# A change to a kernel

A Trainium2 kernel in Tile for eight cores. Each change is traced through the code before it is run; then its result is given, and at the end why.

## The inputs

From the reference program:

~~~python
D_MODEL = 1024
BATCH = 1
SEQ = 2048
DEPTH = 1
D_MIX = D_MODEL
MLSTM_HEADS = 4
MLSTM_DH = (D_MIX // 2) // MLSTM_HEADS
MLSTM_W = MLSTM_HEADS * MLSTM_DH
GLA_HEADS = 4
GLA_DV = (D_MIX // 2) // GLA_HEADS
GLA_DK = GLA_DV // 2
GLA_WV = GLA_HEADS * GLA_DV
GLA_WK = GLA_HEADS * GLA_DK
GLA_GATE_RANK = 16
GLA_GATE_NORM = 16.0
CONV_WIDTH = 4
MLSTM_CHUNK = 128
GLA_CHUNK = 64
D_PROJ = 4 * MLSTM_W + 2 * MLSTM_HEADS + 2 * GLA_WK + 2 * GLA_WV + GLA_GATE_RANK
N_GROUPS = 4
EXPERTS_PER_GROUP = 8
N_EXPERTS = N_GROUPS * EXPERTS_PER_GROUP
TOP_K = 2
D_EXPERT = D_MODEL // 2
MOE_BLOCK = 256
EPS = 1e-6
kernel_name = 'hymba_mlstm_gla_hmoe'
_drawn_inputs = setup_float32
def setup_float32(seed: int = 0) -> dict:
    key = jax.random.key(0)
    ks = jax.random.split(key, 20)
    f32 = jnp.float32
    nrm = lambda k, shape, scale: jax.random.normal(k, shape, f32) * scale
    x = jax.random.normal(ks[0], (BATCH, SEQ, D_MODEL), f32)
    norm_mix = 1.0 + nrm(ks[1], (DEPTH, D_MODEL), 0.02)
    w_in = nrm(ks[2], (DEPTH, D_MODEL, D_PROJ), D_MODEL ** -0.5)
    conv_w = nrm(ks[3], (DEPTH, CONV_WIDTH, 2 * MLSTM_W), CONV_WIDTH ** -0.5)
    conv_b = nrm(ks[4], (DEPTH, 2 * MLSTM_W), 0.02)
    i_bias = nrm(ks[5], (DEPTH, MLSTM_HEADS), 0.1)
    f_bias = jnp.linspace(3.0, 6.0, MLSTM_HEADS, dtype=f32)[None, :] + nrm(ks[6], (DEPTH, MLSTM_HEADS), 0.1)
    b_mlstm_gate = jnp.concatenate([i_bias, f_bias], axis=-1)
    w_gla_gate = nrm(ks[7], (DEPTH, GLA_GATE_RANK, GLA_WK), GLA_GATE_RANK ** -0.5)
    b_gla_gate = nrm(ks[8], (DEPTH, GLA_WK), 0.1)
    head_norm = 1.0 + nrm(ks[9], (DEPTH, D_MIX), 0.02)
    w_out = nrm(ks[10], (DEPTH, D_MIX, D_MODEL), D_MIX ** -0.5)
    norm_ffn = 1.0 + nrm(ks[11], (DEPTH, D_MODEL), 0.02)
    w_group = nrm(ks[12], (DEPTH, D_MODEL, N_GROUPS), D_MODEL ** -0.5)
    b_group = nrm(ks[13], (DEPTH, N_GROUPS), 0.01)
    w_expert = nrm(ks[14], (DEPTH, D_MODEL, N_EXPERTS), D_MODEL ** -0.5)
    b_expert = nrm(ks[15], (DEPTH, N_EXPERTS), 0.01)
    w_gu = nrm(ks[16], (DEPTH, N_EXPERTS, D_MODEL, 2 * D_EXPERT), D_MODEL ** -0.5)
    w_down = nrm(ks[17], (DEPTH, N_EXPERTS, D_EXPERT, D_MODEL), D_EXPERT ** -0.5)
    norm_final = 1.0 + nrm(ks[18], (D_MODEL,), 0.02)
    return {'x': x, 'norm_mix': norm_mix, 'w_in': w_in, 'conv_w': conv_w, 'conv_b': conv_b,
            'b_mlstm_gate': b_mlstm_gate, 'w_gla_gate': w_gla_gate, 'b_gla_gate': b_gla_gate,
            'head_norm': head_norm, 'w_out': w_out, 'norm_ffn': norm_ffn, 'w_group': w_group,
            'b_group': b_group, 'w_expert': w_expert, 'b_expert': b_expert, 'w_gu': w_gu,
            'w_down': w_down, 'norm_final': norm_final}
def setup_float32(seed=0):
    import zlib
    import numpy as np
    out = dict(_drawn_inputs(seed))
    spreads = {}
    factors = {'conv_b': 3.605,
     'head_norm': 2.688,
     'b_group': 22.474,
     'b_expert': 15.99,
     'norm_final': 8.417,
     'norm_ffn': 3.207}
    for name, (base, spread) in spreads.items():
        noise = np.random.default_rng([zlib.crc32(name.encode()), seed]).standard_normal(out[name].shape)
        drawn = base * np.exp(spread * noise) if base else spread * noise
        out[name] = jnp.asarray(drawn.astype(out[name].dtype))
    for name, factor in factors.items():
        out[name] = (out[name] * factor).astype(out[name].dtype)
    return out
def setup_inputs():
    return {k: jnp.asarray(v).astype(jnp.bfloat16) for k, v in setup_float32(0).items()}
~~~

## The kernel

This version passes the check below. Parts that the changes do not touch are left out, as marked.

~~~python
from contextlib import ExitStack
import ml_dtypes
import numpy as np
import concourse.bass as bass
import concourse.tile as tile
from concourse import mybir
from concourse.replica_groups import get_cc_xor_peer_info
BF = mybir.dt.bfloat16
F32 = mybir.dt.float32
I32 = mybir.dt.int32
ACT = mybir.ActivationFunctionType
OP = mybir.AluOpType
AX = mybir.AxisListType
GROUPS = [list(range(8))]
EPS = 1e-6
KS = 128 ** -0.5
SEG = [(h * 129, 129) for h in range(4)] + [(516, 128), (644, 128)]
STW = 772
def input_shard_spec():
    return {}
def _const(nc, name, arr):
    return nc.inline_tensor(np.ascontiguousarray(arr), name=name)
def kernel(tc, ins, outs, dbg=None):
    nc = tc.nc
    sync, act, vec, pool, pe = nc.sync, nc.scalar, nc.vector, nc.gpsimd, nc.tensor
# ... lines 26 to 28 left out
    cp = es.enter_context(tc.sbuf_pool(name="const", bufs=1))
    pp = es.enter_context(tc.psum_pool(name="ps", bufs=1))
    def ps_mm(shape, name, dtype=F32):
        return pp.tile(shape, dtype, tag="mm", bufs=4, name=name)
    def ps_tp(shape, name, dtype=BF):
        return pp.tile(shape, dtype, tag="tp", bufs=2, name=name)
    def ps_sm(shape, name, dtype=F32):
        return pp.tile(shape, dtype, tag="sm", bufs=2, name=name)
    pid = nc.partition_id()
# ... lines 38 to 52 left out
    for c in range(8):
# ... lines 54 to 63 left out
        pt[c, :, 48:80] = np.tile(2048.0 * np.arange(4) - 8192.0, 8)
    ptd = _const(nc, "ptd", pt)
    cbt = cp.tile([128, 768], BF, name="cbt")
    cht = cp.tile([4, 512], F32, name="cht")
    ptt = cp.tile([128, 128], F32, name="ptt")
    identf = cp.tile([128, 128], F32, name="identf")
    ident, negm, ustrict, ones_b, iota_b, causal = (cbt[:, i * 128:(i + 1) * 128] for i in range(6))
    mask_lt, onehot, pidpos = ptt[:, 0:8], ptt[:, 8:16], ptt[:, 16:17]
    p_col, dumt, tabc0, tabc1, rowblk, ecode = ptt[:, 17:18], ptt[:, 108:120], ptt[:, 20:30], ptt[:, 80:90], ptt[:, 32:48], ptt[:, 48:80]
    tabp0, novt = ptt[:, 90:92], ptt[:, 92:96]
    def selneg(h):
        return cht[:, h * 128:(h + 1) * 128]
    def rsqrt(pool_, x, n, name, it=3):
        P = x.shape[0]
        y = pool_.tile([P, n], F32, name=name + "_y")
        t = pool_.tile([P, n], F32, name=name + "_t")
        vec.tensor_scalar(t[:].bitcast(I32), x.bitcast(I32), 1, None, OP.logical_shift_right)
        vec.tensor_scalar(y[:].bitcast(I32), t[:].bitcast(I32), -1.0, 1597463007.0, OP.mult, OP.add)
        for _ in range(it):
            vec.tensor_tensor(t[:], y[:], y[:], OP.mult)
            vec.scalar_tensor_tensor(t[:], t[:], -0.5, x, OP.mult, OP.mult)
            vec.scalar_tensor_tensor(y[:], t[:], 1.5, y[:], OP.add, OP.mult)
        return y
    x = ins["x"]
    xt = cp.tile([128, 2, 1024], BF, name="xt")
    ap_ = ExitStack()
    pw = ap_.enter_context(tc.sbuf_pool(name="phW", bufs=1, side="right"))
    ap2 = ExitStack()
    pa = ap2.enter_context(tc.sbuf_pool(name="phA", bufs=1, side="right"))
    w_in = ins["w_in"]
    gmix = pa.tile([128, 1024], BF, tag="gb", name="gmix")
    act.dma_start(gmix[:], ins["norm_mix"][0:1, :].to_broadcast([128, 1024]))
    act.dma_start(cbt[:], cbd[:, :])
    wg = pw.tile([128, 8, 96], BF, name="wg", offset=98624)
    vec.memset(wg[:], 0.0)
    for b in range(2):
        sync.dma_start(xt[:, b, :], x[0, bass.ds(pid * 256 + b * 128, 128), :])
    xh = pw.tile([128, 1024], BF, name="xh", offset=102208)[0:3, :]
    sync.dma_start(xh, x[0, bass.ds((pid * 256 + 2045) % 2048, 3), :])
    sync.dma_start(ptt[:], ptd[bass.ds(pid, 1), :, :].rearrange("o p c -> (o p) c"))
    for (c0, n, o) in ((2048, 4, 0), (2052, 4, 32), (3592, 16, 64)):
        act.dma_start(wg[:, :, o:o + n], w_in[0, :, c0:c0 + n].rearrange("(k p) c -> p k c", p=128))
    prm = pa.tile([50, 128], BF, name="prm")
    act.dma_start(prm[0:32, :], ins["conv_w"][0].rearrange("i (b p) -> (i b) p", p=128))
    act.dma_start(prm[32:40, :], ins["conv_b"][0].rearrange("(b p) -> b p", p=128))
    act.dma_start(prm[40:42, :], ins["b_gla_gate"][0].rearrange("(b p) -> b p", p=128))
    act.dma_start(prm[42:50, :], ins["norm_ffn"][0].rearrange("(b p) -> b p", p=128))
    bg = pa.tile([36, 1], BF, name="bg")
    sync.dma_start(bg[0:4, :], ins["b_mlstm_gate"][0, 0:4].unsqueeze(1))
    sync.dma_start(bg[32:36, :], ins["b_mlstm_gate"][0, 4:8].unsqueeze(1))
    wgate_b = pa.tile([16, 256], BF, name="wgate_b")
    sync.dma_start(wgate_b[:], ins["w_gla_gate"][0])
    sync.dma_start(cht[:], chd[:, :])
    woff = dict(wqkg=0, wkm=8192, wqm=16384, wvm=24704, wvg=32896, wom=41088, wzg=49280)
    def load_w(name, c0, n, gate=None):
        t = pw.tile([128, 8, n], BF, name=name, offset=woff[name])
        if gate is not None:
            vec.tensor_copy(t[0:1, 0, 0:1], gate)
        sync.dma_start(t[:], w_in[0, :, c0:c0 + n].rearrange("(k p) c -> p k c", p=128))
        return t
    wkm = load_w("wkm", 512, 512)
    wqm = load_w("wqm", 0, 512)
# ... lines 126 to 128 left out
    hn = pa.tile([128, 1024], BF, tag="gb", name="hn")
    sync.dma_start(hn[:], ins["head_norm"][0:1, :].to_broadcast([128, 1024]))
    gffn = pa.tile([128, 1024], BF, name="gffn")
    sync.dma_start(gffn[:], ins["norm_ffn"][0:1, :].to_broadcast([128, 1024]))
    wr_b = cp.tile([128, 8, 36], BF, name="wr_b")
    pool.dma_start(wr_b[:, :, 0:4], ins["w_group"][0].rearrange("(k p) c -> p k c", p=128))
    pool.dma_start(wr_b[:, :, 4:36], ins["w_expert"][0].rearrange("(k p) c -> p k c", p=128))
    rb = cp.tile([128, 36], BF, name="rb")
    pool.dma_start(rb[:, 0:4], ins["b_group"][0:1, :].to_broadcast([128, 4]))
    pool.dma_start(rb[:, 4:36], ins["b_expert"][0:1, :].to_broadcast([128, 32]))
    Xd = nc.dram_tensor("Xd", [2048, 1024], BF)
    Yd = nc.dram_tensor("Yd", [3584, 1024], BF)
    zt = cp.tile([128, 256], BF, name="zt")
    pool.memset(zt[:], 0.0)
    wgu, wdn = [None] * 4, [None] * 4
    def load_gu(e, p_, gate=None, **kw):
        wgu[e] = p_.tile([128, 8, 1024], BF, name=f"wgu{e}", **kw)
        if gate is not None:
            (pool if gate.dtype == BF else vec).tensor_copy(wgu[e][0:1, 0, 0:1], gate)
        sync.dma_start(wgu[e][:], ins["w_gu"][0, bass.ds(pid + 8 * e, 1)].rearrange("o (k p) c -> p (o k) c", p=128))
    def load_dn(e, p_, gate=None, **kw):
        wdn[e] = p_.tile([128, 4, 1024], BF, name=f"wdn{e}", **kw)
        if gate is not None:
            (pool if gate.dtype == BF else vec).tensor_copy(wdn[e][0:1, 0, 0:1], gate)
        sync.dma_start(wdn[e][:], ins["w_down"][0, bass.ds(pid + 8 * e, 1)].rearrange("o (k p) c -> p (o k) c", p=128))
    vec.tensor_copy(identf[:], ident)
    pr_ps = ps_tp([128, 50], "pr_ps")
    pe.transpose(pr_ps[:], prm[:], ident[0:50, 0:50])
    prc = cp.tile([128, 50], F32, name="prc")
    vec.tensor_copy(prc[:], pr_ps[:])
    bgf = pa.tile([36, 1], F32, name="bgf")
    vec.tensor_copy(bgf[0:4, :], bg[0:4, :])
    vec.tensor_scalar(bgf[32:36, :], bg[32:36, :], -1.0, None, OP.mult)
    nbgla = pa.tile([128, 2], F32, name="nbgla")
    vec.tensor_scalar(nbgla[:], prc[:, 40:42], -1.0, None, OP.mult)
    wgate = pw.tile([16, 256], F32, name="wgate", offset=101184)
    vec.tensor_copy(wgate[:], wgate_b[:])
    wr = cp.tile([128, 8, 36], F32, name="wr")
    vec.tensor_tensor(wr[:], wr_b[:], prc[:, 42:50].unsqueeze(2).to_broadcast([128, 8, 36]), OP.mult)
    xT = [pw.tile([128, 8, 260], BF, name=f"xT{i}", offset=73920 + 4160 * i) for i in range(2)]
    ssx = pa.tile([128, 3], F32, name="ssx")
    vec.memset(ssx[:], 1.0)
    scr = pa.tile([128, 1024], BF, tag="jk", name="scr")
    act.activation(scr[:], xt[:, 0, :], ACT.Square, accum_out=ssx[:, 0:1])
    scv = pa.tile([128, 1024], F32, tag="f1k", bufs=2, name="scv")
    vec.scalar_tensor_tensor(scv[:], xt[:, 1, :], 1.0, xt[:, 1, :], OP.mult, OP.mult, accum_out=ssx[:, 1:2])
    act.activation(scr[0:3, :], xh, ACT.Square, accum_out=ssx[0:3, 2:3])
    vec.tensor_scalar(ssx[:], ssx[:], 1.0 / 1024, EPS, OP.mult, OP.add)
    rsx = rsqrt(pa, ssx[:], 3, "rsx")
    vec.tensor_tensor(rsx[:, 2:3], rsx[:, 2:3], pidpos, OP.mult)
    for b in range(3):
        P = 128 if b < 2 else 3
        src = xt[:, b, :] if b < 2 else xh
        xn = pa.tile([128, 1024], F32, tag="f1k", bufs=2, name="xn")
        xs = [pa.tile([128, 1024], BF, tag=f"xs{i}", bufs=1, name=f"xs{i}") for i in range(2)]
        vec.scalar_tensor_tensor(xn[0:P, :], src, rsx[0:P, b:b + 1], gmix[0:P, :], OP.mult, OP.mult)
        act.copy(xs[0][0:P, :], xn[0:P, :])
        vec.tensor_tensor(xs[1][0:P, :], xn[0:P, :], xs[0][0:P, :], OP.subtract)
        for i in range(2):
            W = 128 if b < 2 else 4
            tp = ps_tp([128, 8, W], "xtp")
            for k in range(8):
                pe.transpose(tp[:, k, 0:P], xs[i][0:P, k * 128:(k + 1) * 128], ident[0:P, 0:P])
            o0 = 3 + 128 * b if b < 2 else 0
            if i == 0:
                act.copy(xT[i][:, :, o0:o0 + P], tp[:, :, 0:P])
            else:
                vec.tensor_copy(xT[i][:, :, o0:o0 + P], tp[:, :, 0:P])
    def proj_T(ps, w, c0, M, n0, n1):
        for i in range(2):
            for k in range(8):
                pe.matmul(ps, lhsT=w[:, k, c0:c0 + M], rhs=xT[i][:, k, n0:n1],
                          start=(i == 0 and k == 0), stop=(i == 1 and k == 7))
    def proj_tok(ps, w, b):
        for i in range(2):
            for k in range(8):
                pe.matmul(ps, lhsT=xT[i][:, k, 3 + 128 * b:131 + 128 * b], rhs=w[:, k, :],
                          start=(i == 0 and k == 0), stop=(i == 1 and k == 7))
    psg = ps_mm([96, 256], "psg")
    proj_T(psg[:], wg, 0, 96, 3, 259)
    rgT = pw.tile([16, 256], F32, name="rgT", offset=100160)
    act.copy(rgT[:], psg[64:80, :])
    cs = pa.tile([4, 256], F32, name="cs")
    spf = pa.tile([128, 256], F32, tag="t256", bufs=2, name="spf")[0:4, :]
    act.activation(spf, psg[32:36, :], ACT.Softplus, bias=bgf[32:36, :], scale=-1.0)
    vec.tensor_tensor_scan(cs[:], spf, spf, 0.0, OP.add, OP.bypass)
    gt = pa.tile([128, 256], F32, name="gt")
# ... lines 216 to 218 left out
    p1 = pa.tile([128, 4], F32, name="p1")
# ... lines 220 to 222 left out
    Pc = pw.tile([128, 2, 256], F32, name="Pc", offset=96576)
    for pr in range(2):
        psl = ps_mm([128, 256], "psl")
        pe.matmul(psl[:], lhsT=wgate[:, pr * 128:(pr + 1) * 128], rhs=rgT[:], start=True, stop=True)
        sp = pa.tile([128, 256], F32, tag="t256", bufs=2, name="sp")
# ... lines 228 to 230 left out
    r1 = pa.tile([128, 8, 4], F32, name="r1")
# ... lines 232 to 234 left out
        cc.wait_inc(rv, n, acquire=[r1[:]])
# ... lines 236 to 238 left out
    w_out = pw.tile([128, 8, 1024], BF, name="w_out", offset=24704)
# ... lines 240 to 243 left out
    mmv = pa.tile([4, 8], F32, name="mmv")
    Gc = pa.tile([4, 8], F32, name="Gc")
    zz = pa.tile([4, 8], F32, name="zz")
    j8 = pa.tile([128, 8], F32, name="j8")
    m_in = pa.tile([4, 1], F32, name="m_in")
    zc = pa.tile([4, 1], F32, name="zc")
# ... lines 250 to 260 left out
    wB = pa.tile([128, 6, 8], F32, name="wB")
    vec.tensor_scalar(wB[:, 0:4, :], wBp[:], -1.0, None, OP.mult)
    PG = pa.tile([128, 2, 8], F32, name="PG")
    PGc = pa.tile([128, 2], F32, name="PGc")
# ... lines 265 to 270 left out
    Mr = pa.tile([4, 256], F32, name="Mr")
    vec.tensor_tensor_scan(Mr[:], arow, arow, m_in[:], OP.max, OP.bypass)
    tmpr = pa.tile([128, 256], F32, tag="t256", bufs=2, name="tmpr")[0:4, :]
# ... lines 274 to 276 left out
    nMe = pa.tile([4, 1], F32, name="nMe")
    vec.tensor_scalar(nMe[:], Mr[:, 255:256], -1.0, None, OP.mult)
    act.activation(gt[96:100, :], arow, ACT.Exp, bias=nMe[:])
    gT = pa.tile([128, 2, 4, 4], F32, name="gT")
# ... lines 281 to 284 left out
    aT, betaT, enT, wsT = (gT[:, :, i, :] for i in range(4))
    dbg("aT", aT)
    qkT = pw.tile([128, 8, 256], F32, name="qkT", offset=57472)
    for cbk in (4, 5, 6, 7, 0, 1, 2, 3):
# ... lines 289 to 291 left out
        u = pa.tile([128, 259], F32, tag="u", bufs=2, name="u")
        act.copy(u[:], psu[:])
        c = pa.tile([128, 256], F32, tag="t256", bufs=2, name="c")
# ... lines 295 to 299 left out
    qe = pw.tile([128, 2, 256], F32, name="qe", offset=87360)
    q0 = pw.tile([128, 2, 256], F32, name="q0", offset=89408)
    q2 = pw.tile([128, 2, 128], F32, name="q2", offset=95552)
    ke = pw.tile([128, 2, 256], F32, name="ke", offset=91456)
    kd = pw.tile([128, 2, 256], F32, name="kd", offset=93504)
    sc16 = pa.tile([128, 2, 2], F32, name="sc16")
# ... lines 306 to 308 left out
    nsc16 = pa.tile([128, 2, 2], F32, name="nsc16")
    vec.tensor_scalar(nsc16[:], sc16[:], -1.0, None, OP.mult)
    for pr in range(2):
        d = pa.tile([128, 256], F32, tag="t256", bufs=2, name="d")
# ... lines 313 to 316 left out
        E = pw.tile([128, 5, 256], F32, name="E", offset=82240)
# ... lines 318 to 333 left out
    v1 = pw.tile([128, 2, 4, 129], F32, name="v1", offset=65664)
    vec.memset(v1[:, :, :, 128:129], 1.0)
    vg = pw.tile([128, 2, 512], F32, name="vg", offset=69792)
    for b in range(2):
        psv = ps_mm([128, 512], "psv")
# ... lines 339 to 341 left out
        psv = ps_mm([128, 512], "psv")
        proj_tok(psv[:], wvg, b)
        act.copy(vg[:, b, :], psv[:])
    st = pa.tile([128, STW], F32, tag="st", name="st")
    for h in range(4):
        psC = ps_mm([128, 129], "psC")
        for b in range(2):
            kt = ps_sm([128, 128], "kt")
            pe.transpose(kt[:], qkT[:, 4 + h, b * 128:(b + 1) * 128], identf)
            kw = pa.tile([128, 128], F32, tag="kw", bufs=3, name="kw")
# ... lines 352 to 354 left out
    S0 = pa.tile([128, 2, 128], F32, name="S0")
    dec = pa.tile([128, 2], F32, name="dec")
# ... lines 357 to 359 left out
    for pr in range(2):
        for b in range(2):
            kt = ps_sm([128, 128], "kt")
            pe.transpose(kt[:], kd[:, pr, b * 128:(b + 1) * 128], identf)
            kk = pa.tile([128, 128], F32, tag="kw", bufs=3, name="kk")
# ... lines 365 to 376 left out
    r2 = pw.tile([128, 8, STW], F32, name="r2", offset=0)
# ... lines 378 to 380 left out
        cc.wait_inc(rv, n, acquire=[r2[:]])
    nm = pa.tile([128, 2, 4, 129], F32, name="nm")
    ng = pa.tile([128, 2, 4, 128], F32, name="ng")
    g1 = pa.tile([128, 2, 1024], F32, name="g1")
    Cin = pa.tile([128, STW], F32, tag="st", name="Cin")
    h_ = cp.tile([128, 2, 1024], F32, name="h_")
    ssh = cp.tile([128, 2], F32, name="ssh")
    rsh = cp.tile([128, 2], F32, name="rsh")
    lg = cp.tile([128, 2, 36], F32, name="lg")
    wdr = [cp.tile([128, 8, 4], F32, name=f"wdr{c}") for c in range(2)]
    wd = [cp.tile([128, 8, 4], F32, name=f"wd{c}") for c in range(2)]
    m01 = [cp.tile([128, 32], BF, name=f"m01_{c}") for c in range(2)]
    cm = [cp.tile([128, 8, 4], F32, name=f"cm{c}") for c in range(2)]
    ohl = [cp.tile([128, 8, 128], BF, name=f"ohl{c}") for c in range(2)]
    vb = [cp.tile([128, 8, 5], BF, name=f"vb{c}") for c in range(2)]
    lf = [cp.tile([128, 2, 8], F32, name=f"lf{c}") for c in range(2)]
    base = cp.tile([128, 4], F32, name="base")
    carry = {}
    def intra_m(c):
        s = slice(c * 128, (c + 1) * 128)
        for h in range(4):
            psN = ps_sm([128, 129], "psN")
            for sc in range(c + 1):
                psD = ps_mm([128, 2, 128], "psD")
                pe.matmul(psD[:, 0, :], lhsT=selneg(h), rhs=Mr[:, s], start=True, stop=(sc != c))
                if sc == c:
                    pe.matmul(psD[:, 0, :], lhsT=ident, rhs=negm, start=False, stop=True)
                Dt = pa.tile([128, 128], F32, tag="Dt", bufs=3, name="Dt")
                act.activation(Dt[:], psD[:, 0, :], ACT.Exp, bias=aT[:, sc, h:h + 1])
                pe.matmul(psD[:, 1, :], lhsT=qkT[:, 4 + h, sc * 128:(sc + 1) * 128], rhs=qkT[:, h, s], start=True, stop=True)
                St = pa.tile([128, 128], F32, tag="St", bufs=4, name="St")
                vec.scalar_tensor_tensor(St[:], psD[:, 1, :], KS, Dt[:], OP.mult, OP.mult)
                pe.matmul(psN[:], lhsT=St[:], rhs=v1[:, sc, h, :], start=(sc == 0), stop=(sc == c))
            act.copy(nm[:, c, h, :], psN[:])
    def intra_g(c):
        s = slice(c * 128, (c + 1) * 128)
        for gh in range(4):
            pr, r0 = gh // 2, (gh % 2) * 64
            psA = ps_mm([128, 128], "psA")
            pe.matmul(psA[:], lhsT=ke[r0:r0 + 64, pr, s], rhs=qe[r0:r0 + 64, pr, s], start=True, stop=True)
            At = pa.tile([128, 128], F32, tag="At", bufs=2, name="At")
            vec.tensor_tensor(At[:], psA[:], causal, OP.mult)
            psN = ps_sm([128, 128], "psG")
            pe.matmul(psN[:], lhsT=At[:], rhs=vg[:, c, gh * 128:(gh + 1) * 128], start=True, stop=(c == 0))
            if c == 1:
                pe.matmul(psN[:], lhsT=q2[r0:r0 + 64, pr, :], rhs=S0[r0:r0 + 64, pr, :], start=False, stop=True)
            act.copy(ng[:, c, gh, :], psN[:])
    def gates(c, gi):
        psv = ps_mm([128, 512], "psv")
        proj_tok(psv[:], (wom, wzg)[gi], c)
        gg = g1[:, c, gi * 512:(gi + 1) * 512]
        act.activation(gg, psv[:], ACT.Sigmoid if gi == 0 else ACT.Silu)
        vec.tensor_tensor(gg, gg, hn[:, gi * 512:(gi + 1) * 512], OP.mult)
    def inter(c):
        for h in range(4):
            psI = ps_mm([128, 129], "psI")
            pe.matmul(psI[:], lhsT=qkT[:, h, c * 128:(c + 1) * 128], rhs=Cin[:, h * 129:(h + 1) * 129], start=True, stop=True)
            vec.scalar_tensor_tensor(nm[:, c, h, :], psI[:], betaT[:, c, h:h + 1], nm[:, c, h, :], OP.mult, OP.add)
        for q in range(2):
            psI = ps_mm([128, 2, 128], "psIg")
            r0 = q * 64
            for pr in range(2):
                pe.matmul(psI[:, pr, :], lhsT=q0[r0:r0 + 64, pr, c * 128:(c + 1) * 128],
                          rhs=Cin[r0:r0 + 64, 516 + pr * 128:516 + (pr + 1) * 128], start=True, stop=True)
            ngq = ng[:, c, :, :].rearrange("p (pr q) v -> p pr q v", q=2)[:, :, q, :]
            vec.tensor_tensor(ngq, ngq, psI[:], OP.add)
    def head_norm(c):
        sq = pa.tile([128, 8, 128], F32, tag="f1k", bufs=2, name="sq")
        act.activation(sq[:, 0:4, :], nm[:, c, :, 0:128], ACT.Square)
        act.activation(sq[:, 4:8, :], ng[:, c, :, :], ACT.Square)
        ms = pa.tile([128, 8], F32, tag="ms", bufs=2, name="ms")
        vec.tensor_reduce(ms[:], sq[:], AX.X, OP.add)
        rr = pa.tile([128, 8], F32, tag="rr", bufs=2, name="rr")
        vec.memset(rr[:, 4:8], 1.0)
        vec.scalar_tensor_tensor(rr[:, 0:4], nm[:, c, :, 128], -1.0, nm[:, c, :, 128], OP.mult, OP.max)
        vec.tensor_tensor(rr[:, 0:4], rr[:, 0:4], enT[:, c, :], OP.max)
        vec.reciprocal(rr[:, 0:4], rr[:, 0:4])
        vec.scalar_tensor_tensor(ms[:], ms[:], 1.0 / 128, rr[:], OP.mult, OP.mult)
        vec.tensor_tensor(ms[:], ms[:], rr[:], OP.mult)
        vec.tensor_scalar(ms[:], ms[:], EPS, None, OP.add)
        rs = rsqrt(pa, ms[:], 8, f"hn{c}")
        vec.tensor_tensor(rs[:], rs[:], rr[:], OP.mult)
        return rs
    def gated(c, half, rs):
        y = pa.tile([128, 512], F32, tag="y", bufs=2, name="y")
        for u in range(4):
            src = nm[:, c, u, 0:128] if half == 0 else ng[:, c, u, :]
            vec.scalar_tensor_tensor(y[:, u * 128:(u + 1) * 128], src, rs[:, half * 4 + u:half * 4 + u + 1],
                                     g1[:, c, half * 512 + u * 128:half * 512 + (u + 1) * 128], OP.mult, OP.mult)
        ys = [pa.tile([128, 512], BF, tag=f"ys{i}", bufs=2, name=f"ys{i}") for i in range(2)]
        act.copy(ys[0][:], y[:])
        vec.tensor_tensor(ys[1][:], y[:], ys[0][:], OP.subtract)
        yT = [pw.tile([128, 4, 128], BF, name=f"yT{i}", offset=98624 + 4096 * c + 2048 * half + 1024 * i) for i in range(2)]
        for i in range(2):
            tp = ps_tp([128, 4, 128], "ytp")
            for k in range(4):
                pe.transpose(tp[:, k, :], ys[i][:, k * 128:(k + 1) * 128], ident)
            if i == 0:
                act.copy(yT[i][:], tp[:])
            else:
                vec.tensor_copy(yT[i][:], tp[:])
        return yT
    def out_proj(pso, half, yT):
        for nn in range(2):
            for i in range(2):
                for k in range(4):
                    pe.matmul(pso[nn][:], lhsT=yT[i][:, k, :], rhs=w_out[:, half * 4 + k, nn * 512:(nn + 1) * 512],
                              start=(half == 0 and i == 0 and k == 0), stop=(half == 1 and i == 1 and k == 3))
    def residual(c, pso):
        for nn in range(2):
            vec.tensor_tensor(h_[:, c, nn * 512:(nn + 1) * 512], pso[nn][:], xt[:, c, nn * 512:(nn + 1) * 512], OP.add)
    def router(c):
        scr2 = pa.tile([128, 1024], BF, tag="jk", name="scr2")
        act.activation(scr2[:], h_[:, c, :], ACT.Square, accum_out=ssh[:, c:c + 1])
        sv = pa.tile([128, 1], F32, tag="sv", bufs=2, name="sv")
        vec.tensor_scalar(sv[:], ssh[:, c:c + 1], 1.0 / 1024, EPS, OP.mult, OP.add)
        rv_ = rsqrt(pa, sv[:], 1, f"rsh{c}", 2)
        vec.tensor_copy(rsh[:, c:c + 1], rv_[:])
        hT = pw.tile([128, 8, 128], F32, name="hT", offset=98624 + 4096 * c)
        for half in range(2):
            tp = ps_mm([128, 4, 128], "htp")
            for k in range(4):
                kk = half * 4 + k
                pe.transpose(tp[:, k, :], h_[:, c, kk * 128:(kk + 1) * 128], identf[:])
            (act.copy if half == 0 else vec.tensor_copy)(hT[:, half * 4:half * 4 + 4, :], tp[:])
        psl = ps_sm([128, 36], "pslg")
        for k in range(8):
            pe.matmul(psl[:], lhsT=hT[:, k, :], rhs=wr[:, k, :], start=(k == 0), stop=(k == 7))
        l = lg[:, c, :]
        vec.scalar_tensor_tensor(l, psl[:], rsh[:, c:c + 1], rb[:], OP.mult, OP.add)
        def t_(n, name):
            return pa.tile([128, n], F32, tag=name, bufs=2, name=name)
        gm, ge, oh4, oc4, gex, gs = t_(1, "gm"), t_(4, "ge"), t_(4, "oh4"), t_(4, "oc4"), t_(4, "gex"), t_(1, "gs")
        vec.tensor_reduce(gm[:], l[:, 0:4], AX.X, OP.max)
        vec.tensor_scalar(ge[:], l[:, 0:4], gm[:], None, OP.subtract)
        act.activation(gex[:], ge[:], ACT.Exp, accum_out=gs[:])
        vec.tensor_scalar(oh4[:], ge[:], 0.0, None, OP.is_ge)
        vec.tensor_tensor_scan(oc4[:], oh4[:], oh4[:], 0.0, OP.add, OP.bypass)
        vec.tensor_tensor(oh4[:], oh4[:], oc4[:], OP.mult)
        vec.tensor_scalar(oh4[:], oh4[:], 1.0, -1.0, OP.is_equal, OP.add)
        em, t8, sel, sec, ee, es_ = t_(32, "em"), t_(8, "t8"), t_(32, "sel"), t_(32, "sec"), t_(32, "ee"), t_(1, "es_")
        vec.scalar_tensor_tensor(em[:].rearrange("p (g e) -> p g e", e=8), oh4[:].unsqueeze(2).to_broadcast([128, 4, 8]), 1e30,
                                 l[:, 4:36].rearrange("p (g e) -> p g e", e=8), OP.mult, OP.add)
        vec.max(t8[:], em[:])
        vec.tensor_scalar(ee[:], em[:], t8[:, 0:1], None, OP.subtract)
        act.activation(ee[:], ee[:], ACT.Exp)
        vec.tensor_scalar(sel[:], em[:], t8[:, 1:2], None, OP.is_ge)
        vec.tensor_tensor_scan(sec[:], sel[:], sel[:], 0.0, OP.add, OP.bypass)
        vec.scalar_tensor_tensor(sel[:], sec[:], 2.0, sel[:], OP.is_le, OP.mult)
        vec.scalar_tensor_tensor(ee[:], ee[:], 1.0, sel[:], OP.mult, OP.mult, accum_out=es_[:])
        vec.tensor_tensor(es_[:], es_[:], gs[:], OP.mult)
        vec.reciprocal(es_[:], es_[:])
        vec.tensor_scalar(wd[c][:].rearrange("p s g -> p g s"), ee[:].rearrange("p (g s) -> p g s", g=4), es_[:], None, OP.mult)
    def send(c, cc):
        sx = cc.sems
        n0 = cc.remote_dma_broadcast_einops(wdr[c][:], wd[c][:], remote_sem=sx[0], rearrange="R p S e -> S p R e")
        vec.scalar_tensor_tensor(xt[:, c, :], h_[:, c, :], rsh[:, c:c + 1], gffn[:], OP.mult, OP.mult)
        n1 = cc.remote_dma_broadcast_einops(Xd[c * 1024:(c + 1) * 1024, :].rearrange("(r p) f -> p r f", p=128),
                                            xt[:, c, :], remote_sem=sx[1], repeat="R p f -> S p R f")
        cc.wait_inc(sx[0], n0, acquire=[wdr[c][:]])
        cc.wait_inc(sx[1], n1, acquire=[Xd[c * 1024:(c + 1) * 1024, :]])
    def codes(c):
        def t_(shape, name, dt=F32):
            return cp.tile(shape, dt, tag=name, bufs=1, name=name)
        vec.tensor_scalar(m01[c][:], wdr[c][:].rearrange("p k e -> p (k e)"), 0.0, None, OP.is_gt)
        m3 = m01[c][:].rearrange("p (k e) -> p k e", e=4)
        for e in range(4):
            vec.tensor_tensor_scan(cm[c][:, :, e], m3[:, :, e], m3[:, :, e], 0.0, OP.add, OP.bypass)
        cmx = t_([128, 32], "cmx", BF)
        vec.tensor_tensor(cmx[:], cm[c][:].rearrange("p k e -> p (k e)"), m01[c][:], OP.subtract)
        pos = ps_sm([128, 32], "pos")
        pe.matmul(pos[:], lhsT=ustrict, rhs=m01[c][:], start=True, stop=False)
        pe.matmul(pos[:], lhsT=ones_b, rhs=cmx[:], start=False, stop=True)
        slot = t_([128, 32], "slot")
        vec.tensor_tensor(slot[:], pos[:], ecode[:, 0:32], OP.add)
        if c == 1:
            vec.tensor_tensor(slot[:].rearrange("p (k e) -> p k e", e=4), slot[:].rearrange("p (k e) -> p k e", e=4),
                              base[:].unsqueeze(1).to_broadcast([128, 8, 4]), OP.add)
        vec.tensor_tensor(slot[:], slot[:], m01[c][:], OP.mult)
        code = t_([128, 8], "code")
        vec.tensor_reduce(code[:], slot[:].rearrange("p (k e) -> p k e", e=4), AX.X, OP.add)
        ci = t_([128, 8], "ci", I32)
        vec.tensor_scalar(ci[:], code[:], 8192.0, None, OP.add)
        li = t_([128, 2, 8], "li", I32)
        vec.tensor_scalar(li[:, 0, :], ci[:], 127, None, OP.bitwise_and)
        vec.tensor_scalar(li[:, 1, :], ci[:], 7, None, OP.logical_shift_right)
        vec.tensor_copy(lf[c][:], li[:])
        for k in range(8):
            vec.tensor_scalar(ohl[c][:, k, :], iota_b, lf[c][:, 0, k:k + 1], None, OP.is_equal)
        wt = t_([128, 8], "wt")
        vec.tensor_reduce(wt[:], wdr[c][:], AX.X, OP.add)
        vec.tensor_copy(vb[c][:, :, 2], wt[:])
        vec.tensor_tensor(vb[c][:, :, 3], wt[:], vb[c][:, :, 2], OP.subtract)
        tot = ps_sm([128, 4], "tot")
        totb = t_([128, 4], "totb", BF)
        vec.tensor_copy(totb[:], cm[c][:, 7, :])
        pe.matmul(tot[:], lhsT=ones_b, rhs=totb[:], start=True, stop=True)
        if c == 0:
            vec.tensor_copy(base[:, 0:2], tot[:, 0:2])
            vec.tensor_scalar(base[:, 2:4], tot[:, 2:4], 128.0, 0.0, OP.subtract, OP.max)
        else:
            carry["n"] = t_([128, 4], "nov")
            vec.tensor_tensor(carry["n"][:], tot[:], base[:], OP.add)
    def block_info(parts, nb, d0, p_, sfx):
        inf = ps_sm([128, nb, 5], "inf")
        for pi, (c, tab) in enumerate(parts):
            ohh = p_.tile([128, 8, nb], BF, name="ohh" + sfx, tag=f"ohh{pi}" + sfx, bufs=1)
            vec.tensor_tensor(ohh[:], lf[c][:, 1, :].unsqueeze(2).to_broadcast([128, 8, nb]),
                              tab.unsqueeze(1).to_broadcast([128, 8, nb]), OP.is_equal)
            rhs = p_.tile([128, 8, nb, 5], BF, name="rhs" + sfx, tag=f"rhs{pi}" + sfx, bufs=1)
            vec.tensor_tensor(rhs[:], vb[c][:].unsqueeze(2).to_broadcast([128, 8, nb, 5]),
                              ohh[:].unsqueeze(3).to_broadcast([128, 8, nb, 5]), OP.mult)
            for k in range(8):
                pe.matmul(inf[:], lhsT=ohl[c][:, k, :], rhs=rhs[:, k, :, :],
                          start=(pi == 0 and k == 0), stop=(pi == len(parts) - 1 and k == 7))
        inv = p_.tile([128, nb, 5], F32, name="inv" + sfx)
        vec.tensor_copy(inv[:], inf[:])
        t = p_.tile([128, 3, nb], F32, name="tinf" + sfx)
        ix = p_.tile([128, 2, nb], I32, name="ix" + sfx)
        vec.scalar_tensor_tensor(t[:, 0, :], inv[:, :, 0], 128.0, inv[:, :, 1], OP.mult, OP.add)
        vec.tensor_copy(ix[:, 0, :], t[:, 0, :])
        vec.tensor_scalar(t[:, 1, :], inv[:, :, 4], -1.0, 1.0, OP.mult, OP.add)
        vec.tensor_tensor(t[:, 1, :], t[:, 1, :], dumt[:, d0:d0 + nb], OP.mult)
        vec.tensor_tensor(t[:, 1, :], t[:, 1, :], t[:, 0, :], OP.add)
        vec.tensor_copy(ix[:, 1, :], t[:, 1, :])
        vec.tensor_tensor(t[:, 2, :], inv[:, :, 2], inv[:, :, 3], OP.add)
        return ix, t
    for c in range(2):
        vec.tensor_copy(vb[c][:, :, 0], rowblk[:, c * 8:c * 8 + 8])
        vec.tensor_copy(vb[c][:, :, 1], p_col.to_broadcast([128, 8]))
        vec.memset(vb[c][:, :, 4], 1.0)
    intra_m(0)
    intra_g(0)
    gates(0, 0)
    gates(0, 1)
    intra_m(1)
    for r in range(7):
        for pr in range(2):
            o = 516 + pr * 128
            act.activation(Cin[:, o:o + 128] if r == 0 else r2[:, r, o:o + 128], r2[:, r, o:o + 128],
                           ACT.Copy, scale=wB[:, 4 + pr, r:r + 1])
        if r:
            pool.tensor_tensor(Cin[:, 516:772], Cin[:, 516:772], r2[:, r, 516:772], OP.add)
    for si, (o, n) in enumerate(SEG[0:4]):
        for r in range(7):
            wcol = wB[:, si, r:r + 1]
            if r == 0:
                vec.tensor_scalar(Cin[:, o:o + n], r2[:, r, o:o + n], wcol, None, OP.mult)
            else:
                vec.scalar_tensor_tensor(Cin[:, o:o + n], r2[:, r, o:o + n], wcol, Cin[:, o:o + n], OP.mult, OP.add)
    load_gu(2, pw, offset=0)
    load_dn(2, pw, offset=16384)
    inter(0)
    rs0 = head_norm(0)
    pso = [ps_mm([128, 512], "pso") for _ in range(2)]
    intra_g(1)
    inter(1)
    rs1 = head_norm(1)
    for half in range(2):
        out_proj(pso, half, gated(0, half, rs0))
    residual(0, pso)
    load_gu(3, pw, offset=57472)
    load_dn(3, pw, offset=82240)
    with tc.collective(replica_groups=GROUPS, shared_outs=[wdr[0][:], Xd[0:1024, :]], sems=2) as cc:
        router(0)
        send(0, cc)
    for gi in range(2):
        gates(1, gi)
    pso = [ps_mm([128, 512], "pso") for _ in range(2)]
    out_proj(pso, 0, gated(1, 0, rs1))
    yTb = gated(1, 1, rs1)
    codes(0)
    gate = wdr[0][0:1, 0, 0:1]
    load_gu(0, pw, offset=41088, gate=gate)
    load_dn(0, pw, offset=73920, gate=gate)
    out_proj(pso, 1, yTb)
    residual(1, pso)
    dbg("h_", h_[:])
    ix0, t0 = block_info([(0, tabp0)], 2, 0, cp, "0")
    with tc.collective(replica_groups=GROUPS, shared_outs=[wdr[1][:], Xd[1024:2048, :]], sems=2) as cc:
        router(1)
        send(1, cc)
    ap2.close()
    eb = ExitStack()
    pb = eb.enter_context(tc.sbuf_pool(name="phB", bufs=1, side="right", reuse_waits="tile"))
    gfin = pb.tile([128, 1024], BF, name="gfin")
    yy_last = [None]
    scat = []
    cnt = [0]
    def gather(dst, ix, b, src):
        pool.indirect_dma_start(out=dst, out_offset=None, in_=src,
                                in_offset=bass.IndirectOffsetOnAxis(ap=ix[:, 0, b:b + 1], axis=0))
    def fetch(ix, bs, src, p_=None, sfx=""):
        xgs = []
        for b in bs:
            if p_ is None:
                xg = pw.tile([128, 1024], BF, name="xg", offset=82240 + 8192 + 2048 * (cnt[0] % 4))
                cnt[0] += 1
            else:
                xg = p_.tile([128, 1024], BF, tag="xg" + sfx, bufs=1, name="xg")
            gather(xg[:], ix, b, src)
            xgs.append(xg)
        return xgs
    def expert(e, xgs, ix, t, bs, p_, sfx, bufs, scat=None):
        n = len(bs)
        W = 128 * n
        xgT = p_.tile([128, 8, W], BF, tag=f"xgT{n}" + sfx, bufs=bufs, name="xgT")
        for hf in range(n):
            tp = ps_tp([128, 8, 128], "gtp2")
            for k in range(8):
                pe.transpose(tp[:, k, :], xgs[hf][:, k * 128:(k + 1) * 128], ident)
            (act.copy if (e + hf) % 2 == 0 else vec.tensor_copy)(xgT[:, :, hf * 128:(hf + 1) * 128], tp[:])
        aT_ = p_.tile([128, 4, W], BF, tag=f"actT{n}" + sfx, bufs=bufs, name="actT")
        fs = 2 // n
        for f2 in range(4 // fs):
            psg_ = ps_mm([128, 2, fs, W], "psgu")
            for gu in range(2):
                for fi in range(fs):
                    f0 = gu * 512 + (f2 * fs + fi) * 128
                    for k in range(8):
                        pe.matmul(psg_[:, gu, fi, :], lhsT=wgu[e][:, k, f0:f0 + 128], rhs=xgT[:, k, :],
                                  start=(k == 0), stop=(k == 7))
            sg = p_.tile([128, fs, W], F32, tag=f"sg{n}" + sfx, bufs=bufs, name="sg")
            act.activation(sg[:], psg_[:, 0, :, :], ACT.Silu)
            vec.tensor_tensor(aT_[:, f2 * fs:(f2 + 1) * fs, :], sg[:], psg_[:, 1, :, :], OP.mult)
        for hf, b in enumerate(bs):
            yy = p_.tile([128, 1024], BF, tag="yy" + sfx, bufs=bufs, name="yy")
            for nn in range(2):
                psd = ps_mm([128, 512], "psd")
                for fb in range(4):
                    pe.matmul(psd[:], lhsT=aT_[:, fb, hf * 128:(hf + 1) * 128], rhs=wdn[e][:, fb, nn * 512:(nn + 1) * 512],
                              start=(fb == 0), stop=(fb == 3))
                if nn == 0:
                    act.activation(yy[:, 0:512], psd[:], ACT.Copy, scale=t[:, 2, b:b + 1])
                else:
                    vec.tensor_scalar(yy[:, 512:1024], psd[:], t[:, 2, b:b + 1], None, OP.mult)
            si_ = pool.indirect_dma_start(out=Yd[:, :], out_offset=bass.IndirectOffsetOnAxis(ap=ix[:, 1, b:b + 1], axis=0),
                                          in_=yy[:], in_offset=None)
            if scat is not None:
                yy_last[0] = yy
                for other in scat:
                    tc.declare_no_dep(si_.ins, other.ins, reason="a token has at most one slot on a core")
                scat.append(si_)
    xx = [fetch(ix0, [i], Xd[0:1024, :]) for i in range(2)]
    gate = xx[1][0][0:1, 0:1]
    load_gu(1, pw, offset=24704, gate=gate)
    load_dn(1, pb, gate=gate)
    sync.dma_start(gfin[:], ins["norm_final"][:].unsqueeze(0).to_broadcast([128, 1024]))
    for i in range(2):
        expert(2 + i, xx[i], ix0, t0, [i], cp, "", 2, scat)
    codes(1)
    ix1, t1 = block_info([(0, tabc0), (1, tabc1)], 10, 2, pb, "1")
    nv = pb.tile([128, 5], F32, name="nv")
    vec.tensor_tensor(nv[:, 0:4], carry["n"][:], novt, OP.subtract)
    vec.tensor_scalar(nv[:, 0:4], nv[:, 0:4], 0.0, None, OP.max)
    nvi = pb.tile([128, 5], I32, name="nvi")
    vec.tensor_reduce(nv[:, 4:5], nv[:, 0:4], AX.X, OP.max)
    vec.tensor_copy(nvi[:], nv[:])
    vec.tensor_scalar(nvi[:], nvi[:], 7, None, OP.logical_shift_right)
    plan = [(0, [0, 1]), (1, [2, 3]), (2, [4]), (3, [5])]
    xx = [fetch(ix1, bs, Xd[:, :]) for e, bs in plan]
    for (e, bs), xg in zip(plan, xx):
        expert(e, xg, ix1, t1, bs, pb if len(bs) == 2 else cp, "", 2 if len(bs) == 1 else 1, scat)
    yr = [pb.tile([128, 8, 1024], BF, name=f"yr{c}") for c in range(2)]
    rov = nc.values_load(nvi[0:1, 4:5], min_val=0, max_val=15)
    with tc.If(rov > 0):
        for e in range(4):
            rove = nc.values_load(nvi[0:1, e:e + 1], min_val=0, max_val=15)
            with tc.If(rove > 0):
                expert(e, fetch(ix1, [6 + e], Xd[:, :], pb, "o"), ix1, t1, [6 + e], pb, "o", 1)
                with tc.If(rove > 1):
                    tabs = pb.tile([128, 2], F32, name=f"tabs{e}")
                    vec.tensor_scalar(tabs[:, 0:1], tabc0[:, 6 + e:7 + e], 1.0, None, OP.add)
                    vec.tensor_scalar(tabs[:, 1:2], tabc1[:, 6 + e:7 + e], 1.0, None, OP.add)
                    with tc.For_i(1, rove, 1):
                        ixo, to = block_info([(0, tabs[:, 0:1]), (1, tabs[:, 1:2])], 1, 0, pb, "o")
                        vec.tensor_scalar(tabs[:], tabs[:], 1.0, None, OP.add)
                        expert(e, fetch(ixo, [0], Xd[:, :], pb, "o"), ixo, to, [0], pb, "o", 1)
    ssf = pb.tile([128, 2], F32, name="ssf")
    eps = pb.tile([128, 1], F32, name="eps")
    vec.memset(eps[:], EPS)
    hg = pb.tile([128, 1024], F32, name="hg")
    jk3 = pb.tile([128, 1024], BF, tag="xgo", bufs=1, name="jk3")
    with tc.collective(replica_groups=GROUPS, shared_outs=[yr[0][:], yr[1][:], wgu[0][:], wgu[1][:]], sems=4) as cc:
        sy = cc.sems
        ny = [cc.remote_dma_broadcast_einops(yr[c][:], Yd[c * 1024:(c + 1) * 1024, :].rearrange("(s p) f -> s p f", p=128),
                                             remote_sem=sy[c], rearrange="R S p f -> S p R f") for c in range(2)]
        act.activation(jk3[0:1, 0:1], yy_last[0][0:1, 0:1], ACT.Sqrt, scale=0.0)
        for c in range(2):
            cc.wait_inc(sy[c], ny[c], acquire=[yr[c][:]])
            psy = ps_mm([128, 512], "psy")
            for r in range(8):
                pe.matmul(psy[:], lhsT=ident, rhs=yr[c][:, r, 0:512], start=(r == 0), stop=(r == 7))
# ... lines 774 to 776 left out
            vec.tensor_tensor(h_[:, c, 0:512], psy[:], h_[:, c, 0:512], OP.add)
            act.activation(jk3[:], h_[:, c, :], ACT.Square, accum_out=ssf[:, c:c + 1])
            act.activation(ssf[:, c:c + 1], ssf[:, c:c + 1], ACT.Sqrt, scale=1.0 / 1024, bias=eps[:])
            vec.tensor_tensor(hg[:], h_[:, c, :], gfin[:], OP.mult)
            vec.reciprocal(ssf[:, c:c + 1], ssf[:, c:c + 1])
# ... lines 782 to 784 left out
            for arm in tc.SwitchCoreId([mybir.EngineType.Pool], n=128):
# ... lines 786 to 790 left out
                else:
                    total = sum(get_cc_xor_peer_info(arm.logical + r, r, node_id_4=arm.node_id_4).peer_dma_mask.bit_count()
                                for r in range(1, 8))
                    cc.wait_inc(sy[2 + c], total, acquire=[wgu[c][:]])
        for c in range(2):
            sync.dma_start(out[0].rearrange("(r b p) d -> b p r d", b=2, p=128)[c][:, 1:8, :], wgu[c][:, 1:8, :])
# ... lines 797 to 800 left out
~~~

## The check

Each version is built for the chip and then run in the instruction-level simulator with its race detector on. The run must end, and the outputs must be finite and agree with the reference within bounds. A version can fail by a data race, a semaphore race, a deadlock, NaN or inf, wrong values, a read of memory that it has not written, or a refusal by the build. The simulator fills memory that was never written with NaN and refuses most reads of bytes that still belong to an earlier tile. Tile gives a tile its slot at its first write; tiles of one tag take their slots in the order in which the code first writes them, while other ready work may be reordered; a deadlock over slots is found when the kernel is built.

## Change 1, to the kernel above

~~~diff
--- before.py
+++ after.py
@@ -145,12 +145,14 @@
         wgu[e] = p_.tile([128, 8, 1024], BF, name=f"wgu{e}", **kw)
         if gate is not None:
             (pool if gate.dtype == BF else vec).tensor_copy(wgu[e][0:1, 0, 0:1], gate)
-        sync.dma_start(wgu[e][:], ins["w_gu"][0, bass.ds(pid + 8 * e, 1)].rearrange("o (k p) c -> p (o k) c", p=128))
+        for q in range(4):
+            sync.dma_start(wgu[e][:, 2 * q:2 * q + 2, :], ins["w_gu"][0, bass.ds(pid + 8 * e, 1), q * 256:(q + 1) * 256].rearrange("o (k p) c -> p (o k) c", p=128))
     def load_dn(e, p_, gate=None, **kw):
         wdn[e] = p_.tile([128, 4, 1024], BF, name=f"wdn{e}", **kw)
         if gate is not None:
             (pool if gate.dtype == BF else vec).tensor_copy(wdn[e][0:1, 0, 0:1], gate)
-        sync.dma_start(wdn[e][:], ins["w_down"][0, bass.ds(pid + 8 * e, 1)].rearrange("o (k p) c -> p (o k) c", p=128))
+        for q in range(2):
+            sync.dma_start(wdn[e][:, 2 * q:2 * q + 2, :], ins["w_down"][0, bass.ds(pid + 8 * e, 1), q * 256:(q + 1) * 256].rearrange("o (k p) c -> p (o k) c", p=128))
     vec.tensor_copy(identf[:], ident)
     pr_ps = ps_tp([128, 50], "pr_ps")
     pe.transpose(pr_ps[:], prm[:], ident[0:50, 0:50])
@@ -429,8 +431,14 @@
         psv = ps_mm([128, 512], "psv")
         proj_tok(psv[:], (wom, wzg)[gi], c)
         gg = g1[:, c, gi * 512:(gi + 1) * 512]
-        act.activation(gg, psv[:], ACT.Sigmoid if gi == 0 else ACT.Silu)
-        vec.tensor_tensor(gg, gg, hn[:, gi * 512:(gi + 1) * 512], OP.mult)
+        ex = pa.tile([128, 512], F32, tag="y", bufs=2, name="ex")
+        act.activation(ex[:], psv[:], ACT.Exp, scale=-1.0)
+        vec.tensor_scalar(ex[:], ex[:], 1.0, None, OP.add)
+        if gi == 0:
+            pool.tensor_tensor(gg, hn[:, 0:512], ex[:], OP.divide)
+        else:
+            vec.tensor_tensor(gg, psv[:], hn[:, 512:1024], OP.mult)
+            pool.tensor_tensor(gg, gg, ex[:], OP.divide)
     def inter(c):
         for h in range(4):
             psI = ps_mm([128, 129], "psI")
@@ -444,28 +452,29 @@
                           rhs=Cin[r0:r0 + 64, 516 + pr * 128:516 + (pr + 1) * 128], start=True, stop=True)
             ngq = ng[:, c, :, :].rearrange("p (pr q) v -> p pr q v", q=2)[:, :, q, :]
             vec.tensor_tensor(ngq, ngq, psI[:], OP.add)
-    def head_norm(c):
-        sq = pa.tile([128, 8, 128], F32, tag="f1k", bufs=2, name="sq")
-        act.activation(sq[:, 0:4, :], nm[:, c, :, 0:128], ACT.Square)
-        act.activation(sq[:, 4:8, :], ng[:, c, :, :], ACT.Square)
-        ms = pa.tile([128, 8], F32, tag="ms", bufs=2, name="ms")
-        vec.tensor_reduce(ms[:], sq[:], AX.X, OP.add)
-        rr = pa.tile([128, 8], F32, tag="rr", bufs=2, name="rr")
-        vec.memset(rr[:, 4:8], 1.0)
-        vec.scalar_tensor_tensor(rr[:, 0:4], nm[:, c, :, 128], -1.0, nm[:, c, :, 128], OP.mult, OP.max)
-        vec.tensor_tensor(rr[:, 0:4], rr[:, 0:4], enT[:, c, :], OP.max)
-        vec.reciprocal(rr[:, 0:4], rr[:, 0:4])
+    def head_norm():
+        ms = pa.tile([128, 2, 8], F32, name="ms")
+        rr = pa.tile([128, 2, 8], F32, name="rr")
+        vec.memset(rr[:, :, 4:8], 1.0)
+        vec.scalar_tensor_tensor(rr[:, :, 0:4], nm[:, :, :, 128], -1.0, nm[:, :, :, 128], OP.mult, OP.max)
+        vec.tensor_tensor(rr[:, :, 0:4], rr[:, :, 0:4], enT, OP.max)
+        vec.reciprocal(rr[:, :, 0:4], rr[:, :, 0:4])
+        for c in range(2):
+            sq = pa.tile([128, 8, 128], F32, tag="f1k", bufs=2, name="sq")
+            act.activation(sq[:, 0:4, :], nm[:, c, :, 0:128], ACT.Square)
+            act.activation(sq[:, 4:8, :], ng[:, c, :, :], ACT.Square)
+            vec.tensor_reduce(ms[:, c, :], sq[:], AX.X, OP.add)
         vec.scalar_tensor_tensor(ms[:], ms[:], 1.0 / 128, rr[:], OP.mult, OP.mult)
         vec.tensor_tensor(ms[:], ms[:], rr[:], OP.mult)
         vec.tensor_scalar(ms[:], ms[:], EPS, None, OP.add)
-        rs = rsqrt(pa, ms[:], 8, f"hn{c}")
-        vec.tensor_tensor(rs[:], rs[:], rr[:], OP.mult)
+        rs = rsqrt(pa, ms[:].rearrange("p c u -> p (c u)"), 16, "hn")
+        vec.tensor_tensor(rs[:], rs[:], rr[:].rearrange("p c u -> p (c u)"), OP.mult)
         return rs
     def gated(c, half, rs):
         y = pa.tile([128, 512], F32, tag="y", bufs=2, name="y")
         for u in range(4):
             src = nm[:, c, u, 0:128] if half == 0 else ng[:, c, u, :]
-            vec.scalar_tensor_tensor(y[:, u * 128:(u + 1) * 128], src, rs[:, half * 4 + u:half * 4 + u + 1],
+            vec.scalar_tensor_tensor(y[:, u * 128:(u + 1) * 128], src, rs[:, c * 8 + half * 4 + u:c * 8 + half * 4 + u + 1],
                                      g1[:, c, half * 512 + u * 128:half * 512 + (u + 1) * 128], OP.mult, OP.mult)
         ys = [pa.tile([128, 512], BF, tag=f"ys{i}", bufs=2, name=f"ys{i}") for i in range(2)]
         act.copy(ys[0][:], y[:])
@@ -611,9 +620,10 @@
         vec.memset(vb[c][:, :, 4], 1.0)
     intra_m(0)
     intra_g(0)
+    intra_m(1)
+    intra_g(1)
     gates(0, 0)
     gates(0, 1)
-    intra_m(1)
     for r in range(7):
         for pr in range(2):
             o = 516 + pr * 128
@@ -631,34 +641,31 @@
     load_gu(2, pw, offset=0)
     load_dn(2, pw, offset=16384)
     inter(0)
-    rs0 = head_norm(0)
-    pso = [ps_mm([128, 512], "pso") for _ in range(2)]
-    intra_g(1)
     inter(1)
-    rs1 = head_norm(1)
-    for half in range(2):
-        out_proj(pso, half, gated(0, half, rs0))
-    residual(0, pso)
+    rs = head_norm()
+    gates(1, 0)
+    gates(1, 1)
     load_gu(3, pw, offset=57472)
     load_dn(3, pw, offset=82240)
+    pso = [ps_mm([128, 512], "pso") for _ in range(2)]
+    for half in range(2):
+        out_proj(pso, half, gated(0, half, rs))
+    residual(0, pso)
+    load_gu(0, pw, offset=41088)
+    pso = [ps_mm([128, 512], "pso") for _ in range(2)]
+    yTa, yTb = gated(1, 0, rs), gated(1, 1, rs)
+    out_proj(pso, 0, yTa)
     with tc.collective(replica_groups=GROUPS, shared_outs=[wdr[0][:], Xd[0:1024, :]], sems=2) as cc:
         router(0)
         send(0, cc)
-    for gi in range(2):
-        gates(1, gi)
-    pso = [ps_mm([128, 512], "pso") for _ in range(2)]
-    out_proj(pso, 0, gated(1, 0, rs1))
-    yTb = gated(1, 1, rs1)
-    codes(0)
-    gate = wdr[0][0:1, 0, 0:1]
-    load_gu(0, pw, offset=41088, gate=gate)
-    load_dn(0, pw, offset=73920, gate=gate)
     out_proj(pso, 1, yTb)
     residual(1, pso)
     dbg("h_", h_[:])
-    ix0, t0 = block_info([(0, tabp0)], 2, 0, cp, "0")
+    codes(0)
+    load_dn(0, pw, offset=73920, gate=wdr[0][0:1, 0, 0:1])
     with tc.collective(replica_groups=GROUPS, shared_outs=[wdr[1][:], Xd[1024:2048, :]], sems=2) as cc:
         router(1)
+        ix0, t0 = block_info([(0, tabp0)], 2, 0, cp, "0")
         send(1, cc)
     ap2.close()
     eb = ExitStack()
@@ -681,7 +688,7 @@
             gather(xg[:], ix, b, src)
             xgs.append(xg)
         return xgs
-    def expert(e, xgs, ix, t, bs, p_, sfx, bufs, scat=None):
+    def expert(e, xgs, ix, t, bs, p_, sfx, bufs, scat=None, mid=None):
         n = len(bs)
         W = 128 * n
         xgT = p_.tile([128, 8, W], BF, tag=f"xgT{n}" + sfx, bufs=bufs, name="xgT")
@@ -703,6 +710,7 @@
             sg = p_.tile([128, fs, W], F32, tag=f"sg{n}" + sfx, bufs=bufs, name="sg")
             act.activation(sg[:], psg_[:, 0, :, :], ACT.Silu)
             vec.tensor_tensor(aT_[:, f2 * fs:(f2 + 1) * fs, :], sg[:], psg_[:, 1, :, :], OP.mult)
+        mid = mid and mid()
         for hf, b in enumerate(bs):
             yy = p_.tile([128, 1024], BF, tag="yy" + sfx, bufs=bufs, name="yy")
             for nn in range(2):
@@ -721,15 +729,16 @@
                 for other in scat:
                     tc.declare_no_dep(si_.ins, other.ins, reason="a token has at most one slot on a core")
                 scat.append(si_)
+        return mid
     xx = [fetch(ix0, [i], Xd[0:1024, :]) for i in range(2)]
     gate = xx[1][0][0:1, 0:1]
     load_gu(1, pw, offset=24704, gate=gate)
     load_dn(1, pb, gate=gate)
     sync.dma_start(gfin[:], ins["norm_final"][:].unsqueeze(0).to_broadcast([128, 1024]))
-    for i in range(2):
-        expert(2 + i, xx[i], ix0, t0, [i], cp, "", 2, scat)
+    expert(2, xx[0], ix0, t0, [0], cp, "", 2, scat)
     codes(1)
-    ix1, t1 = block_info([(0, tabc0), (1, tabc1)], 10, 2, pb, "1")
+    ix1, t1 = expert(3, xx[1], ix0, t0, [1], cp, "", 2, scat,
+                     lambda: block_info([(0, tabc0), (1, tabc1)], 10, 2, pb, "1"))
     nv = pb.tile([128, 5], F32, name="nv")
     vec.tensor_tensor(nv[:, 0:4], carry["n"][:], novt, OP.subtract)
     vec.tensor_scalar(nv[:, 0:4], nv[:, 0:4], 0.0, None, OP.max)
~~~

### Trace

1. Hunks, in order.
 a. `load_gu` / `load_dn`: one sync DMA per weight becomes four or two, in slices `[:, 2*q:2*q+2, :]`.
 b. `gates`: Sigmoid/Silu become Exp, add 1 and a Pool divide, with new tile `ex` in pa tag "y".
 c. `head_norm`: both chunks at once, `ms`/`rr` [128,2,8], rsqrt width 16; `gated` indexes `c * 8 + ...`.
 d. `intra_m(1)`, `intra_g(1)` go ahead of `gates(0, *)`.
 e. The middle is reordered: `gates(1, *)` before loads 3 and 0, `load_gu(0)` ungated, both `gated(1, *)` before `router(0)`, `codes(0)` after `residual(1)`, `block_info` for `ix0` inside the second collective.
 f. `expert` gets `mid` and returns its result; `codes(1)` goes between experts 2 and 3, `block_info` for `ix1` inside expert 3.

2. Hunk a, shapes. Source `[0, ds(pid+8e,1), q*256:(q+1)*256]` is [1,256,1024]; with p=128, k=2, giving [128,2,1024].
 For q=0 it lands in k 0..1, q=1 in 2..3, q=3 in 6..7, holding rows 768..1023. Row k*128+p stays at (p,k). For `wdn`, q=1 carries rows 256..511 into k 2..3. All bytes are covered once.

3. Hunk a, gating. The gate copy writes only `[0:1, 0, 0:1]`, inside slice q=0. Can q=1..3 start before the old owner of the bytes is finished?
 They have no overlap with the gate element, so the gate no longer orders them directly. The old owner's accesses do: Tile makes a release that depends on all accessors, and a tile in those bytes waits for it.
 The gate reads `wdr[0]` or `xx[1]`, neither of which lies in the loaded bytes, so it only delays the load. The loss is timing; byte ownership rests on the releases, checked next.

4. Byte ranges in pw against the new order.
 - `wgu[2]` 0..16384 and `wdn[2]` 16384..24576 lie over `r2` (0..24704), last read by the Cin loops above them.
 - `wgu[3]` 57472..73856 lies over `qkT` (to 65664), `v1` (to 69792), `vg` (to 73888). The last readers are `inter(1)`, `intra_m(1)` and `intra_g(1)`, all above it.
 - `wdn[3]` 82240..90432 lies over `E`, `qe` (87360..89408), `q0` (89408..91456). `intra_g(1)` reads `qe` and `inter(1)` reads `q0`, both above.
 - `wgu[0]` 41088..57472 is exactly `wom` (41088..49280) plus `wzg` (49280..57472). Without its gate, could it replace weights before chunk 1's gates? `gates(1, 0)` and `gates(1, 1)` now precede it in the code, so their reads are accessors of the old tiles.
 - `wdn[0]` 73920..82112 lies over `xT` (73920..82240), last read by `gates(1, 1)`, above.
 - `wgu[1]` 24704..41088 lies over `w_out`; the last reader is `out_proj(pso, 1, yTb)`, above.

5. `yT` and `hT`. `yT` for c=1 occupies 102720..106816; `hT` of `router(0)` occupies 98624..102720. Now `yTb` is live across `router(0)`: any overlap? The ranges meet at 102720 and do not intersect.
 The four c=1 tiles start at 102720, 103744, 104768 and 105792, disjoint. `hT` of `router(1)` at 102720 follows `out_proj(pso, 1, yTb)`. The c=0 `yT` tiles are consumed before `router(0)`.

6. Hunk b, operands. `ex` is SBUF fp32; `hn` is SBUF bf16; `gg` is in `g1`, SBUF. The Pool divide therefore touches no PSUM, which the Trainium skill's page on PSUM forbids to GpSimd. The multiply `psv` by `hn` is on Vector with one PSUM input, within the same page's limit of one.
 Act's Exp and Vector's multiply both read `psv`: can they collide in the bank? Tile serializes two engines on one bank.
 Is `OP.divide` legal on Pool? The Trainium skill does not list GpSimd ALU operations, so this stays a small open risk.

7. Hunk b, values. gi=0: `hn / (1 + exp(-z))` is sigmoid times norm. gi=1: `z * hn / (1 + exp(-z))` is silu times norm. For inputs normalized and weights of scale D_MODEL^-0.5, z is of order one times `norm_mix` near 1, so exp(-z) stays far from fp32 overflow. The denominator exceeds 1.
 For gi=1 `gg` is written by Vector, then divided in place by Pool, an exact elementwise overlay ordered by Tile.

8. Tag "y", two slots of 2048 bytes: first writes in code order are four `ex`, then four `y`. Each `ex` ends at its Pool divide, needing only `hn` and `ex` (and `gg`). Pool's earlier work is not dependent on any later `ex`. Each `y` ends at the subtract for `ys[1]`. No tile waits on a later one of the tag, so no slot cycle.

9. Hunk c. `nm[:, :, :, 128]` is [128,2,4]; `enT` is `gT[:, :, 2, :]`, already an AP of [128,2,4]; `rr[:, :, 0:4]` matches. `rr[:, :, 4:8]` is set to 1.0.
 For c=0 and c=1, `sq` takes the two slots of "f1k" and `tensor_reduce` fills `ms[:, c, :]`, so all 16 columns are written before the scaling. The flattened `(c u)` view is contiguous, and rsqrt gets P=128, n=16.
 `gated(0,0,rs)` reads columns 0..3; `gated(1,1,rs)` reads 12..15, the last four. `rs` already includes `rr`. `head_norm()` follows `inter(0)` and `inter(1)`, so `nm` and `ng` are complete. `ms` and `rr` together go from two slots each to one, so growth is not an issue.

10. Hunk d. `intra_g(1)` needs `q2`, `S0`, `qe`, `ke`, `vg`, all produced before the function definitions. It writes `ng[:, 1]`, which `inter(1)` then adds to. The order is correct.

11. PSUM slots. "mm" has four. The chunk 0 `pso` holds two until `residual(0)`. Chunk 1 `pso` holds two from `out_proj(pso, 0, yTa)` through `router(0)`, whose two `htp` tiles need two more: four in all. Each `htp` frees after its copy to `hT`, without need of `pso`. `pslg` is on "sm". Then `out_proj(pso, 1, yTb)` and `residual(1)` release `pso`.
 Could `pso`'s accumulation be spoiled by the transposes between its halves? They go to other tiles, hence other banks; a start clears bits only in its own bank.

12. Exchange. `send(0, cc)` writes `xt[:, 0, :]` after `residual(0)` has read it; `residual(1)` reads `xt[:, 1, :]`, untouched until `send(1)`. `codes(0)` reads `wdr[0]` after the first collective's `acquire=[wdr[c][:]]`, and fills `lf[0]`, `vb[0]`, `ohl[0]` before `block_info` reads them.
 Inside the second collective that call uses PE, Vector and one "sm" tile, and touches neither `wdr[1]` nor the `Xd` half being shared. No wait_inc or semaphore changes count.

13. Hunk f. In expert 3, `mid()` runs `block_info` after `codes(1)` has filled `lf[1]`, `vb[1]`, `carry["n"]`. It holds one "sm" tile, which `expert` does not use. The tuple is returned to `ix1, t1`; other calls have `mid=None` and discard the return. Both scatters still go into `scat`.

14. Weighing. The riskiest new access is the ungated `load_gu(0, pw, offset=41088)` over `wom` and `wzg`; it is closed by `gates(1, 1)` standing above it in the code. What remains is the Pool divide's legality and the ungated slices' dependence on release tracking. Neither shows a failure in the printed lines, so the forecast is a pass.

Verdict before the run: it passes the check (chance of passing: 83 in 100).

### Result

The version was refused by the build.

~~~text
AssertionError: tensor_tensor on nc.gpsimd: divide with in0 dt.bfloat16, in1 dt.float32 and out dt.float32 has no Pool-engine datapath: with a floating-point out the Pool engine runs only pow, or add, subtract and mult on floating-point inputs (neuron-cc: NCC_IBIR766 "the Pool engine only supports pow/add/subtract/mult for float TensorTensor", or NCC_IXCG966 / NCC_IXCG083 when in0 is a 32- or 64-bit integer); use nc.vector.tensor_tensor
~~~

## Trying a fix

The build refuses a `tensor_tensor` on `nc.gpsimd` with `divide`, in0 bfloat16, in1 float32 and out float32. Those dtypes are `hn`, `ex` and `gg` in `pool.tensor_tensor(gg, hn[:, 0:512], ex[:], OP.divide)`, the `gi == 0` arm that change 1 added to `gates`. Step 6 left this legality open and step 14 carried it into the pass forecast. With a floating-point out, a Pool `tensor_tensor` has only pow, or add, subtract and mult on floating-point inputs. The `gi == 1` line divides fp32 `gg` by fp32 `ex`, also with an fp32 out, so it would be refused next. A repair must supply the quotient without a Pool divide in both arms. One Vector reciprocal of `ex` after the add serves both, and both Pool instructions become multiplies, which keeps the Exp form and the final step on Pool.

~~~diff
--- before.py
+++ after.py
@@ -435,9 +435,10 @@
         act.activation(ex[:], psv[:], ACT.Exp, scale=-1.0)
         vec.tensor_scalar(ex[:], ex[:], 1.0, None, OP.add)
+        vec.reciprocal(ex[:], ex[:])
         if gi == 0:
-            pool.tensor_tensor(gg, hn[:, 0:512], ex[:], OP.divide)
+            pool.tensor_tensor(gg, hn[:, 0:512], ex[:], OP.mult)
         else:
             vec.tensor_tensor(gg, psv[:], hn[:, 512:1024], OP.mult)
-            pool.tensor_tensor(gg, gg, ex[:], OP.divide)
+            pool.tensor_tensor(gg, gg, ex[:], OP.mult)
     def inter(c):
         for h in range(4):
~~~

Both Pool instructions now use mult on floating-point inputs, which the message allows, and every operand stays in SBUF. The reciprocal is in place on `ex`, whose value is above 1, so it adds no tile, slot or zero divisor; it adds one rounding in fp32. The main remaining risk is a second fault hidden by the early refusal, in the reordered middle, the sliced weight loads or the ungated `load_gu(0)`. The traced byte ranges and PSUM slots show none. Chance of passing: 86 in 100.

The patched version passed the check.

The pass confirms that both Pool multiplies build and that the reordered kernel agrees within the bounds; the patched version was not run on a chip. The patch cures the fault and adds no ordering beyond the data's own. It gives up the divide on Pool: the reciprocal is now Vector work. The forecast's "value is above 1" should read at least 1, since fp32 rounding can leave exactly 1.

## Why change 1 failed

The rule comes from the build's own message: an elementwise `tensor_tensor` on Pool with a floating-point out has a short list of operations, and division is not on it. Operand placement and elementwise ordering, which the trace checked, do not enter into that test. Before the change `gates` put nothing on Pool: Act applied Sigmoid or Silu, and Vector multiplied by `hn`. The bf16 `hn` still feeds Pool in the patched `gi == 0` line, so the mixed dtypes alone were not the objection.

On a chip. The build refuses this version, so no program exists and nothing reaches a chip.

The trace in hindsight. Step 6 reached the right operation, asked "Is `OP.divide` legal on Pool?" and left it as "a small open risk". Step 14 repeated the doubt and still forecast a pass, so an unproved operation was treated as probably legal.

The printed code gave a warning. Its only other Pool `tensor_tensor` is `pool.tensor_tensor(Cin[:, 516:772], Cin[:, 516:772], r2[:, r, 516:772], OP.add)`. Divide appears on no engine in the printed lines of the earlier kernel, and the reciprocals there go through `vec.reciprocal`. This does not prove the rule, but nothing printed supported a Pool divide.

Step 9's "from two slots each to one" is true of slots, but each new slot holds twice as much, [128, 2, 8] against [128, 8], so the payload bytes stay equal. The conclusion on space is unaffected.

To carry over. When a change moves elementwise float arithmetic to the Pool engine, check the ALU operation itself as well as memory and dtype: by the message, a `tensor_tensor` with a floating-point out there runs only pow, or add, subtract and mult on floating-point inputs, so a divide needs another form, such as the Vector reciprocal and Pool multiply used here.
